# A change to a kernel

A Trainium2 kernel in raw Bass. Each change is traced through the code before it is run; then its result is given, and at the end why.

## The inputs

From the reference program:

~~~python
D_MODEL = 1024
BATCH = 1
SEQ = 1024
DEPTH = 2
EPS_RMS = 1e-6
EPS_LN = 1e-5
CONV_K = 4
CHUNK = 128
SSD_HEADS = 16
SSD_HEAD_DIM = 64
D_SSD = SSD_HEADS * SSD_HEAD_DIM
SSD_GROUPS = 2
SSD_STATE = 64
XBC = D_SSD + 2 * SSD_GROUPS * SSD_STATE
SGU_GROUPS = 8
SGU_CH = 128
D_SGU = SGU_GROUPS * SGU_CH
IN_COLS = D_SSD + XBC + SSD_HEADS + 2 * D_SGU
MIX_OUT = D_SSD + D_SGU
LRU_WIDTH = D_MODEL
LRU_HEADS = 8
LRU_BW = LRU_WIDTH // LRU_HEADS
LRU_C = 8.0
MOE_GROUPS = 4
EXPERTS_PER_GROUP = 8
N_EXPERTS = MOE_GROUPS * EXPERTS_PER_GROUP
TOP_K = 2
D_EXPERT = 512
DISPATCH_BLOCK = 128
N_EVEN = (DEPTH + 1) // 2
N_ODD = DEPTH // 2
kernel_name = "hybrid_ssd_sgu_rglru_hmoe"
~~~

The reference program's inputs, by name, type and shape:

~~~text
x: float32 [1, 1024, 1024]
norm_mix: float32 [2, 1024]
norm_ffn: float32 [2, 1024]
norm_final: float32 [1024]
ev_w_in: float32 [1, 1024, 4368]
ev_conv_w: float32 [1, 4, 1280]
ev_conv_b: float32 [1, 1280]
ev_dt_bias: float32 [1, 16]
ev_a_log: float32 [1, 16]
ev_d_skip: float32 [1, 16]
ev_ssd_norm: float32 [1, 1024]
ev_ln_v_g: float32 [1, 1024]
ev_ln_v_b: float32 [1, 1024]
ev_spatial_w: float32 [1, 8, 128, 128]
ev_spatial_b: float32 [1, 8, 128]
ev_w_out: float32 [1, 2048, 1024]
od_w_in: float32 [1, 1024, 2048]
od_conv_w: float32 [1, 4, 1024]
od_conv_b: float32 [1, 1024]
od_w_a: float32 [1, 8, 128, 128]
od_b_a: float32 [1, 1024]
od_w_i: float32 [1, 8, 128, 128]
od_b_i: float32 [1, 1024]
od_lam: float32 [1, 1024]
od_w_out: float32 [1, 1024, 1024]
moe_w_group: float32 [2, 1024, 4]
moe_b_group: float32 [2, 4]
moe_w_expert: float32 [2, 1024, 32]
moe_b_expert: float32 [2, 32]
moe_w1: float32 [2, 32, 1024, 512]
moe_w3: float32 [2, 32, 1024, 512]
moe_w2: float32 [2, 32, 512, 1024]
~~~

## The kernel

This version passes the check below. Parts that the changes do not touch are left out, as marked.

~~~python
from contextlib import ExitStack
import numpy as np
import concourse.bass as bass
from concourse import mybir
F32 = mybir.dt.float32
F32R = mybir.dt.float32r
BF16 = mybir.dt.bfloat16
I32 = mybir.dt.int32
U32 = mybir.dt.uint32
ALU = mybir.AluOpType
ACT = mybir.ActivationFunctionType
AX = mybir.AxisListType.X
P = 128
T = 1024
D = 1024
MT = T // P
KD = D // P
H = 16
HP = 64
SG = 2
# ... lines 21 to 23 left out
XBC0, DT0, U0, V0 = 1024, 2304, 2320, 3344
XTILES = 10
NE, EG, GE = 32, 4, 8
F = 512
LRU_C = 8.0
BLK = 128
OVF = (2 * T) // BLK - 1
YROWS = (NE + OVF) * BLK
EPS_RMS, EPS_LN = 1e-6, 1e-5
BIG = 1e30
# ... lines 34 to 47 stand in the diff
NORM_MIX0, LN_G, LN_B, SSD_NORM, NORM_FFN0, NORM_MIX1, NORM_FFN1, NORM_FINAL = range(8)
class Chain:
    def __init__(self, eng, sem):
        self.eng, self.sem, self.n = eng, sem, 0
    def add(self, ins):
        self.n += 1
        ins.then_inc(self.sem, 1)
    def wait(self):
        self.eng.wait_ge(self.sem, self.n)
    def step(self, ins):
        self.add(ins)
        self.wait()
def trunk(nc, A, out):
    with ExitStack() as ctx:
        base = (nc.sbuf_base + 63) // 64 * 64
        place = [base]
# ... lines 64 to 68 left out
        def at(name, shape, dtype, offset):
            return nc.alloc_sbuf_tensor_at(name, shape, dtype, offset=offset)
        def sem(name):
            return ctx.enter_context(nc.semaphore(name))
        r_at = region(65536)
        r_raw = region(16384)
        r_whi = region(32768)
        r_wlo = region(32768)
        r_v = region(32768)
        ATH = at("act_t_hi", [P, KD, T], F32R, r_at)
        ATL = at("act_t_lo", [P, KD, T], F32R, r_at + 32768)
        WRAW = at("w_raw", [P, 2, 4, 512], F32, r_raw)
        WHI = at("w_hi", [P, 4, 4, 512], F32R, r_whi)
        WLO = at("w_lo", [P, 4, 4, 512], F32R, r_wlo)
        V = at("wide", [P, MT, D], F32, r_v)
# ... lines 84 to 91 left out
        SIL = at("moe_silu", [P, F], F32, r_v + 28672)
# ... lines 93 to 106 stand in the diff
        CONST = small("const", [P, 5 * P + 64])
        IDENT, UINC, USTR, IOTA, ONES = (CONST[:, P * i:P * (i + 1)] for i in range(5))
# ... lines 109 to 112 left out
        IDENTB, NEGB = CBF[:, 0:P], CBF[:, P:2 * P]
# ... lines 114 to 120 stand in the diff
        RSTD = small("rstd", [P, 56])
# ... lines 122 to 138 left out
        UT = [scratch("uz", f"t{i}", [P, 512]) for i in range(2)]
# ... lines 140 to 143 left out
        BCT = [scratch("ssd", n, [P, T]) for n in ("bt", "ct")]
        DT = scratch("ssd", "dt", [P, MT, H])
        ADT = scratch("ssd", "adt", [P, MT, H])
        CACC = [scratch("ssd", f"conv{i}", [P, T]) for i in range(2)]
        o_c = plans["ssd"] - 8192 + r_s
# ... lines 149 to 157 stand in the diff
        LOG = scratch("moe", "logits", [P, MT, EG + NE])
# ... lines 159 to 183 left out
        XRC = [scratch("lru", "xr", [P, T]), GAM[1]]
# ... lines 185 to 189 left out
        OXG = at("ovf_xg", [P, D], F32, r_v + 8192)
# ... lines 191 to 193 left out
        OGT = at("ovf_gt", [P, 4, P], F32, r_v + 20480)
# ... lines 195 to 201 stand in the diff
        HD = nc.dram_tensor("scratch_h", [T, D], F32).ap()
        YB = nc.dram_tensor("scratch_yb", [YROWS, D], F32).ap()
        phase_s = sem("phase_finished")
        const_in, vec_in, wsp_in, wr_in = sem("const_in"), sem("vectors_in"), sem("spatial_w_in"), sem("router_w_in")
        gain_in = [sem("gain_in0"), sem("gain_in1")]
        dve_ch, act_ch, pool_ch = sem("dve_chain"), sem("act_chain"), sem("pool_chain")
        dve_loop = [sem("ovf_pos_set0"), sem("ovf_pos_set1")]
        raw_in = [sem(f"raw_in{i}") for i in range(12)]
        w_hi_done, w_lo_done, pass_done = sem("w_hi_done"), sem("w_lo_done"), sem("pass_done")
        step_mm, step_use = sem("step_products"), sem("step_consumed")
        n_sq, n_ms, n_rstd, n_h = sem("norm_sq"), sem("norm_ms"), sem("norm_rstd"), sem("norm_h")
# ... lines 213 to 220 stand in the diff
        zero_st = sem("zeros_stored")
        r_mm, r_log = sem("router_products"), sem("router_logits")
        m_hi, m_lo, m_unit = sem("moe_hi"), sem("moe_lo"), sem("moe_unit_used")
        m_xtr, m_xhi, m_xlo = sem("moe_x_turned"), sem("moe_x_hi"), sem("moe_x_lo")
        m_silu, m_gmul, m_gtr = sem("moe_silu"), sem("moe_gated"), sem("moe_g_turned")
        m_ghi, m_glo, m_yev = sem("moe_g_hi"), sem("moe_g_lo"), sem("moe_y_out_of_psum")
# ... lines 227 to 240 left out
        dve_chain = Chain(nc.vector, dve_ch)
        def finished(eng, k):
            eng.drain().then_inc(phase_s, 1)
            eng.wait_ge(phase_s, 4 * k)
        def rows(t, m):
            return t[m * P:(m + 1) * P, :]
# ... lines 247 to 253 stand in the diff
            nc.scalar.activation(h, x, ACT.Square, accum_out=SS[:, q:q + 1]).then_inc(n_sq, 1)
        def dve_mean(dve, q):
            dve.wait_ge(n_sq, sq_index(q))
            nc.vector.tensor_scalar(MS[:, q:q + 1], SS[:, q:q + 1], 1.0 / D, EPS_RMS, ALU.mult, ALU.add).then_inc(n_ms, 1)
# ... lines 258 to 260 left out
        def dve_scale(dve, q, x, h, gain):
            dve.wait_ge(n_rstd, q + 1)
            nc.vector.scalar_tensor_tensor(out=h, in0=x, scalar=RSTD[:, q:q + 1], in1=gain, op0=ALU.mult,
                                           op1=ALU.mult).then_inc(n_h, 1)
# ... lines 265 to 277 left out
        def act_turn_hi(act, ti, m):
            for hb in range(2):
                act.wait_ge(n_tr, 2 * ti + hb + 1)
                nc.scalar.activation(ATH[:, 4 * hb:4 * hb + 4, m * P:(m + 1) * P],
                                     PS[:, 6 + hb, :].rearrange("p (c t) -> p c t", c=4), ACT.Copy).then_inc(n_hi, 1)
        def dve_turn_lo(dve, ti, m):
            for hb in range(2):
                dve.wait_ge(n_hi, 2 * ti + hb + 1)
# ... lines 286 to 299 stand in the diff
            w = SLICES[s][3]
            for h in range(2):
                act.wait_ge(raw_in[h], mixer_raw(s))
                if s >= 2:
                    act.wait_ge(pass_done, s - 1)
                nc.scalar.activation(WHI[:, 2 * (s % 2) + h, :, 0:w], WRAW[:, h, :, 0:w], ACT.Copy).then_inc(w_hi_done, 1)
        def dve_split(dve, s):
            w = SLICES[s][3]
            for h in range(2):
                dve.wait_ge(w_hi_done, 2 * s + h + 1)
                slot = 2 * (s % 2) + h
                nc.vector.tensor_tensor(WLO[:, slot, :, 0:w], WRAW[:, h, :, 0:w], WHI[:, slot, :, 0:w].bitcast(F32),
                                        ALU.subtract).then_inc(w_lo_done, 1)
        def three(o, lh, ll, rh, rl, first, last):
            nc.tensor.matmul(o, lh, rh, start=first, stop=False)
            nc.tensor.matmul(o, lh, rl, start=False, stop=False)
            return nc.tensor.matmul(o, ll, rh, start=False, stop=last)
        def pe_token_step(pe, s, m, u, u0):
            if m == 0:
                pe.wait_ge(w_lo_done, 2 * s + 2)
            if u - u0 >= 4:
                pe.wait_ge(step_use, u - 3)
            bank = (u - u0) % 4
            for k in range(KD):
                slot, c = 2 * (s % 2) + k // 4, k % 4
                mm = three(PS[:, bank, :], ATH[:, k, m * P:(m + 1) * P], ATL[:, k, m * P:(m + 1) * P],
                           WHI[:, slot, c, :], WLO[:, slot, c, :], k == 0, k == KD - 1)
            mm.then_inc(step_mm, 1)
        def pe_pass_end(s):
            nc.tensor.drain().then_inc(pass_done, 1)
        def pe_chan_step(pe, s, j, u, u0):
# ... lines 331 to 335 left out
            for nh in range(2):
                for k in range(KD):
                    slot, c = 2 * (s % 2) + k // 4, k % 4
# ... lines 339 to 344 left out
        def head_bc(t, m, n):
            return t[:, m, :].unsqueeze(2).to_broadcast([P, H, n])
# ... lines 347 to 380 left out
        def dve_phase0(dve):
# ... lines 382 to 393 left out
            nc.vector.tensor_copy(IDENTB, IDENT)
            nc.vector.tensor_scalar(NEGB, UINC, -1.0, BIG, ALU.add, ALU.mult)
        def pool_phase0(pool):
# ... lines 397 to 408 stand in the diff
                pe.wait_ge(n_h, m + 1)
                pe_turn(pe, m, HTILE[m % 2])
            pe.wait_ge(vec_in, 16 * VEC_DMAS)
            nc.tensor.transpose(PS[:, 5, 0:CV_N], V[0:CV_N, 0, 0:P], IDENT[0:CV_N, 0:CV_N]).then_inc(p_tok, 1)
# ... lines 413 to 478 left out
        def pe_spatial(pe, m):
            pe.wait_ge(n_h, Q_LN + m + 1)
            for hb in range(2):
                pe.wait_ge(d_tok, 2 + 2 * (m - 1) + hb + 1 if m else 2)
                for g in range(4):
                    mm = nc.tensor.matmul(PS[:, 4 + hb, g * P:(g + 1) * P], WSPT[:, 4 * hb + g, :],
                                          V[:, m, (4 * hb + g) * P:(4 * hb + g + 1) * P], start=True, stop=True)
                mm.then_inc(p_tok, 1)
# ... lines 487 to 493 stand in the diff
            for n in range(2):
                act_split(act, S_U + n + 1)
                for m in range(MT):
                    u = U_U + 8 * n + m
                    act.wait_ge(step_mm, u + 1)
# ... lines 499 to 510 left out
        def pool_phase2(pool):
            for n in range(2):
                for m in range(MT):
                    pool.wait_ge(d_tok, D_U + 8 * n + m + 1)
                    pool.dma_start(rows(YG, m)[:, n * 512:(n + 1) * 512], V[:, m, n * 512:(n + 1) * 512])\
                        .then_inc(tile_st[0], 16)
            pool.wait_ge(tile_st[0], 16 * 16)
        def pe_phase2(pe):
            for n in range(2):
# ... lines 520 to 564 stand in the diff
                    continue
# ... lines 566 to 569 left out
                act.wait_ge(step_mm, U_X + j + 1)
                if j >= 5:
                    act.wait_ge(p_tok, P_X + 1 + 2 * (j - 4))
                nc.scalar.activation(acc[:], two_banks(2 * (j % 2)), ACT.Identity, bias=COLV[:, CV_CB + t:CV_CB + t + 1],
# ... lines 574 to 579 stand in the diff
            return A_X + (2 * j + 2 if j < 2 else 6 if j == 3 else 2 * j + 2)
        def act_softplus(act):
            act.wait_ge(d_tok, D_X + 1)
            nc.scalar.activation(SP2, SP1, ACT.Exp, scale=-1.0).then_inc(a_tok, 1)
            nc.scalar.activation(HROW[:, 1, :], HROW[:, 1, :], ACT.Exp).then_inc(a_tok, 1)
        def log1p_of(ch, u, z, w):
# ... lines 586 to 592 left out
                ch.step(nc.vector.tensor_scalar(u, u, 2.0 / c, None, ALU.add))
# ... lines 594 to 605 stand in the diff
                    dve.wait_ge(p_tok, P_X + 1)
                    ch.step(nc.vector.tensor_tensor(DT[:], PS[:, 4, 0:MT * H].rearrange("p (m h) -> p m h", m=MT),
                                                    HROW[:, 0, :].unsqueeze(1).to_broadcast([P, MT, H]), ALU.add))
                    dt = DT[:].rearrange("p m h -> p (m h)")
                    nc.vector.scalar_tensor_tensor(out=SP1, in0=dt, scalar=-1.0, in1=dt, op0=ALU.mult, op1=ALU.max).then_inc(d_tok, 1)
# ... lines 611 to 621 left out
                src = two_banks(2 * (j % 2))
                for tap in (2, 1, 0):
# ... lines 624 to 629 left out
                    else:
# ... lines 631 to 642 stand in the diff
            pe.wait_ge(step_use, U_X + 1)
            for nh in range(2):
                for k in range(KD):
                    slot, c = k // 4, k % 4
# ... lines 647 to 650 left out
            for j in range(3, 12):
# ... lines 652 to 661 left out
                if j >= 4:
                    i = j - 1
                    pe.wait_ge(a_tok, a_count(i))
                    for hb in range(2):
                        if i == 3:
                            pe.wait_ge(d_tok, D_X + 1)
                        else:
                            pe.wait_ge(d_tok, D_X + 1 + 2 * (i - 4) + hb + 1)
                        for q in range(4):
                            m = 4 * hb + q
# ... lines 672 to 711 stand in the diff
                                              start=True, stop=True)
# ... lines 713 to 735 stand in the diff
            act.wait_ge(d_tok, D_S + 1)
            for t in (ECL, ECS):
# ... lines 738 to 751 stand in the diff
            dve.wait_ge(gain_in[1], 32)
            dve.wait_ge(p_tok, P_S + 1)
            ch.add(nc.vector.memset(STATE[:], 0.0))
            ch.add(nc.vector.tensor_copy(CSC[:].rearrange("p m h -> p (m h)"), PS[:, 0, 0:P]))
            ch.add(nc.vector.tensor_copy(ECL[:].rearrange("p m h -> p (m h)"), PS[:, 1, 0:P]))
            ch.wait()
            ch.step(nc.vector.tensor_copy(ECS[:], CSC[:]))
            nc.vector.tensor_tensor(DEC[:], ECL[:], CSC[:], ALU.subtract).then_inc(d_tok, 1)
# ... lines 760 to 766 stand in the diff
                xs = V[:, m, :].rearrange("p (h n) -> p h n", h=H)
# ... lines 768 to 805 stand in the diff
                pool_rstd(pool, Q_SSD + m)
        def sp_router_w(sp, layer):
            if layer:
                sp.wait_ge(r_mm, 8)
            sp.dma_start(WR[:, :, 0:EG], A["moe_w_group"][layer].rearrange("(c p) g -> p c g", p=P)).then_inc(wr_in, 16)
            sp.dma_start(WR[:, :, EG:], A["moe_w_expert"][layer].rearrange("(c p) g -> p c g", p=P)).then_inc(wr_in, 16)
        def sp_residual(sp, layer, n):
            src = A["x"][0] if layer == 0 else X2
            for m in range(MT):
                j = 8 * n + m
                if j >= 2:
                    sp.wait_ge(step_use, (U_O if layer else U_A) + j - 1)
                sp.dma_start(RES[m % 2][:], rows(src, m)[:, n * 512:(n + 1) * 512]).then_inc(res_in[m % 2], 16)
        def res_count(layer, j):
# ... lines 820 to 846 stand in the diff
                pe.wait_ge(n_lo, 2 * (T_SGU + m) + 2)
                pe_token_step(pe, 11, m, U_A + 16 + m, U_A)
            pe_pass_end(11)
            pe_last_pass(pe, 0, 12, U_A + 24, U_A)
# ... lines 851 to 914 left out
        def act_phase6(act):
            act_split(act, 10)
            act_split(act, 11)
            for m in range(MT):
                act.wait_ge(step_mm, U_A + 8 + m + 1)
                act_turn_hi(act, T_SGU + m, m)
            act_split(act, 12)
            act_last_pass(act, 0, U_A + 24)
        def dve_phase6(dve):
# ... lines 924 to 930 left out
            def add(n, m):
                u = U_A + 16 + 8 * n + m
                dve.wait_ge(step_mm, u + 1)
                sl = V[:, m, n * 512:(n + 1) * 512]
                nc.vector.tensor_tensor(sl, PS[:, (u - U_A) % 4, :], sl, ALU.add).then_inc(step_use, 1)
# ... lines 936 to 940 left out
        def pool_phase6(pool):
            pool_last_pass(pool, 0, U_A + 24)
# ... lines 943 to 950 left out
        def pe_route(pe, layer):
            pe.wait_ge(d_tok, D_R[layer] + 2)
            for i in range(MT - 1):
                nc.tensor.matmul(PS[:, 0, (i + 1) * NE:MT * NE].rearrange("p (m e) -> p m e", e=NE), ONES,
                                 MM[:, i, :].unsqueeze(1).to_broadcast([P, MT - 1 - i, NE]), start=(i == 0), stop=False,
                                 skip_group_check=True)
# ... lines 957 to 1236 left out
            def step(i, par):
                e = 2 * i + par if isinstance(i, int) else NE
                lo(i, par, 0)
                lo(i, par, 1)
                if e >= 1:
                    gate(i, par)
                x_lo(i, par)
                lo(i, par, 2)
                lo(i, par, 3)
                if e >= 1:
                    g_lo(i, par)
                    lo(i, par, 4)
                    lo(i, par, 5)
# ... lines 1250 to 1307 left out
        def pool_ovf(pool, layer):
            def body(s):
                pool.wait_ge(o_v[layer], s * 6 + (OV_B + 2))
                pool.sem_inc(gather_go, 1)
                pool.indirect_dma_start(out=OXG[:], out_offset=None, in_=HD[:, :],
                                        in_offset=bass.IndirectOffsetOnAxis(ap=OIDX[:, 0:1], axis=0)).then_inc(o_xg[layer], 16)
                pool.wait_ge(o_yst[layer], s * 16 + 16)
            ovf_loop(pool, body)
# ... lines 1316 to 1344 left out
        def act_ovf(act, layer):
            def body(s):
                act.wait_ge(o_p[layer], s * 5 + (OP_B + 3))
                nc.scalar.activation(OSIL[:], PS[:, 0, :], ACT.Silu).then_inc(o_a[layer], 1)
            ovf_loop(act, body)
        def dve_ovf(dve, layer):
# ... lines 1351 to 1451 left out
        def lru_n(t, i):
# ... lines 1453 to 1459 stand in the diff
                sp_slice(sp, s)
# ... lines 1461 to 1522 left out
        def dve_phase11(dve):
# ... lines 1524 to 1533 left out
            for j in range(2 * KD + 1):
                if j in (4, 8, 12):
                    dve_split(dve, S_I + 1 + j // 4)
                if KD <= j < 2 * KD:
                    t = j - KD
                    dve.wait_ge(l_a, ident_n(t))
                    src, acc = two_banks(2 * (j % 2)), XRC[t % 2]
# ... lines 1541 to 1549 left out
                if j > KD:
# ... lines 1551 to 1553 left out
                    dve.wait_ge(step_use, U_I + KD + t + 1)
# ... lines 1555 to 1557 left out
                    ch.step(nc.vector.tensor_tensor(ig, ig, th, ALU.mult))
# ... lines 1559 to 1565 stand in the diff
        def pe_phase12(pe):
            pe.wait_ge(l_lo, KD)
            for m in range(MT):
                pe_token_step(pe, S_O, m, U_O + m, U_O)
            pe_pass_end(S_O)
            pe_last_pass(pe, 1, S_O + 1, U_O + 8, U_O)
        def act_phase12(act):
            for k in range(KD):
                nc.scalar.activation(ATH[:, k, :], V[:, k, :], ACT.Copy).then_inc(l_hi, 1)
            act_split(act, S_O + 1)
            act_last_pass(act, 1, U_O + 8)
        def dve_phase12(dve):
            for k in range(KD):
                dve.wait_ge(l_hi, k + 1)
                nc.vector.tensor_tensor(ATL[:, k, :], V[:, k, :], ATH[:, k, :].bitcast(F32), ALU.subtract).then_inc(l_lo, 1)
            for m in range(MT):
                if m == 1:
                    dve_split(dve, S_O + 1)
                dve_add_res(dve, 1, m, 0, U_O + m, U_O)
            dve_last_pass(dve, 1, U_O + 8, lambda m: dve_add_res(dve, 1, m, 1, U_O + 8 + m, U_O))
        def pool_phase12(pool):
            pool_last_pass(pool, 1, U_O + 8)
        @block.sync
        def _(sp):
# ... lines 1590 to 1596 stand in the diff
            for layer in range(2):
                if layer:
# ... lines 1599 to 1610 stand in the diff
            act_phase0(act)
            finished(act, 1)
            act_phase1(act)
# ... lines 1614 to 1642 stand in the diff
            finished(dve, 1)
            dve_phase1(dve)
# ... lines 1645 to 1673 stand in the diff
            finished(pool, 1)
            pool_phase1(pool)
# ... lines 1676 to 1701 stand in the diff
            finished(pe, 1)
            pe_phase1(pe)
# ... lines 1704 to 1732 stand in the diff
    c[:, 0:P] = np.eye(P)
# ... lines 1734 to 1756 left out
~~~

## The check

Each version is built for the chip and then run in the instruction-level simulator with its race detector on. The run must end, and the outputs must be finite and agree with the reference within bounds. A version can fail by a data race, a semaphore race, a deadlock, NaN or inf, wrong values, a read of memory that it has not written, or a refusal by the build. The simulator fills memory that was never written with NaN and refuses most reads of bytes that still belong to an earlier tile.

## Change 1, to the kernel above

~~~diff
--- before.py
+++ after.py
@@ -34,14 +34,14 @@
 SLICES = (
     [("ev_w_in", 0, V0, 512), ("ev_w_in", 0, V0 + 512, 512),
      ("ev_w_in", 0, U0, 512), ("ev_w_in", 0, U0 + 512, 512),
+     ("ev_w_in", 0, XBC0 + 1024, 272), ("ev_w_in", 0, XBC0, 512), ("ev_w_in", 0, XBC0 + 512, 512),
      ("ev_w_in", 0, 0, 512), ("ev_w_in", 0, 512, 512),
-     ("ev_w_in", 0, XBC0 + 1024, 272), ("ev_w_in", 0, XBC0, 512), ("ev_w_in", 0, XBC0 + 512, 512),
      ("ev_w_out", 0, 0, 512), ("ev_w_out", 0, 512, 512),
      ("ev_w_out", 1024, 0, 512), ("ev_w_out", 1024, 512, 512)]
     + [("od_w_in", 0, c, 512) for c in (0, 512, 1024, 1536)]
     + [("od_w_out", 0, 0, 512), ("od_w_out", 0, 512, 512)]
 )
-S_V, S_U, S_Z, S_X2, S_X0, S_A, S_B, S_I, S_O = 0, 2, 4, 6, 7, 9, 11, 13, 17
+S_V, S_U, S_X2, S_X0, S_Z, S_A, S_I, S_O = 0, 2, 4, 5, 7, 9, 13, 17
 N_SL0 = 13
 CV_CW, CV_CB, CV_SB = 0, 40, 50
 CV_OW, CV_OB, CV_BA, CV_BI, CV_LAM, CV_N = 58, 90, 98, 106, 114, 122
@@ -93,14 +93,8 @@
         GAT = at("moe_gated", [P, F], F32, r_v + 30720)
         CX = [at(f"comb_x{i}", [P, D], F32, r_v + 4096 * i) for i in range(4)]
         CY = [at(f"comb_y{i}", [P, D], F32, r_v + 16384 + 4096 * i) for i in range(4)]
-        XD = at("ssd_xd", [P, H, HP], F32, r_whi)
-        XDD = at("ssd_xdd", [P, H, HP], F32, r_whi + 4096)
-        EX = [at(f"ssd_e{i}", [P, 4, P], F32, r_whi + 8192 + 2048 * i) for i in range(2)]
-        STATE = at("ssd_state", [P, 8, HP], F32, r_whi + 12288)
-        BM = at("ssd_b", [P, P], F32, r_whi + 14336)
-        ZS = [at(f"ssd_z{i}", [P, D], F32, r_wlo + 4096 * i) for i in range(2)]
-        YT = at("ssd_t", [P, H, HP], F32, r_wlo + 8192)
-        YS = at("ssd_y", [P, H, HP], F32, r_wlo + 12288)
+        EX = [at(f"ssd_e{i}", [P, 4, P], F32, r_raw + 8192 + 2048 * i) for i in range(2)]
+        ZS = at("ssd_z", [P, D], F32, r_raw + 12288)
         def small(name, shape, dtype=F32):
             n = int(np.prod(shape[1:])) * (2 if dtype == BF16 else 4)
             return at(name, shape, dtype, region(n))
@@ -114,7 +108,10 @@
         COLV = small("colvecs", [P, CV_N])
         HROW = small("head_rows", [P, 3, H])
         RB = small("router_bias", [P, 2, EG + NE])
+        BM = at("ssd_b", [P, P], F32, place[0])
         WR = small("router_w", [P, KD, EG + NE])
+        XDD = at("ssd_xdd", [P, H, HP], F32, place[0])
+        ECL = at("ssd_ecl", [P, MT, H], F32, place[0])
         GAM = [small(f"gain{i}", [P, D]) for i in range(2)]
         SS = small("ss", [P, 56])
         MS = small("ms", [P, 56])
@@ -149,9 +146,9 @@
         CSC = at("ssd_cs", [P, MT, H], F32, o_c)
         DEC = at("ssd_dec", [P, MT, H], F32, o_c + 512)
         ECS = at("ssd_ecs", [P, MT, H], F32, o_c + 1024)
-        ECL = at("ssd_ecl", [P, MT, H], F32, o_c + 1536)
-        ECL2 = at("ssd_ecl2", [P, MT, 8], F32, o_c + 2048)
-        NCL = at("ssd_ncl", [P, MT, H], F32, o_c + 2560)
+        ECL2 = at("ssd_ecl2", [P, MT, 8], F32, o_c + 1536)
+        XD = at("ssd_xd", [P, H, HP], F32, o_c + 1792)
+        STATE = at("ssd_state", [P, 8, HP], F32, o_c + 5888)
         RES = [scratch("moe", f"res{i}", [P, 512]) for i in range(2)]
         HM = [scratch("moe", f"h{i}", [P, D]) for i in range(2)]
         HTF = scratch("moe", "ht", [P, KD, P])
@@ -195,7 +192,6 @@
         OY = at("ovf_y", [P, D], F32, r_v + 22528)
         OIDX = at("ovf_idx", [P, 1], I32, r_v + 26624)
         PS = ctx.enter_context(nc.psum_tensor("psum", [P, 8, 512], F32))
-        ZD = nc.dram_tensor("scratch_z", [T, D], F32).ap()
         YG = nc.dram_tensor("scratch_ysgu", [T, D], F32).ap()
         XM = nc.dram_tensor("scratch_xmid", [T, D], F32).ap()
         X2 = nc.dram_tensor("scratch_x2", [T, D], F32).ap()
@@ -213,8 +209,7 @@
         n_tr, n_hi, n_lo = sem("tile_turned"), sem("turned_hi"), sem("turned_lo")
         x_in = [sem("x_in0"), sem("x_in1")]
         tile_st = [sem("tile_stored0"), sem("tile_stored1")]
-        z_st = [sem("z_stored0"), sem("z_stored1")]
-        z_in = [sem("z_in0"), sem("z_in1")]
+        yg_in = [sem("ysgu_in0"), sem("ysgu_in1")]
         res_in = [sem("residual_in0"), sem("residual_in1")]
         a_tok, d_tok, p_tok, g_tok = sem("act_step"), sem("dve_step"), sem("pe_step"), sem("pool_step")
         h_st, xm_st = [sem("h_stored0"), sem("h_stored1")], sem("xmid_stored")
@@ -247,7 +242,7 @@
         Q_MIX0, Q_LN, Q_SSD, Q_FFN, Q_MIX1, Q_FIN = 0, 8, 16, (24, 40), 32, 48
         T_MIX0, T_SSD, T_SGU, T_FFN, T_MIX1 = 0, 8, 16, (24, 40), 32
         L_OF = {0: 0, 8: 8, 16: 16, 32: 24}
-        U_V, U_U, U_Z, U_X, U_A, U_I, U_O = 0, 16, 32, 48, 59, 91, 107
+        U_V, U_U, U_X, U_A, U_I, U_O = 0, 16, 32, 43, 75, 91
         def sq_index(q):
             return q + 1 if q < 8 else q - 7
         def act_square(q, x, h):
@@ -286,14 +281,16 @@
                 sl = (slice(None), slice(4 * hb, 4 * hb + 4), slice(m * P, (m + 1) * P))
                 nc.vector.tensor_tensor(ATL[sl], PS[:, 6 + hb, :].rearrange("p (c t) -> p c t", c=4),
                                         ATH[sl].bitcast(F32), ALU.subtract).then_inc(n_lo, 1)
-        def sp_slice(sp, s):
+        def sp_half_slice(sp, s, h):
             name, r0, c0, w = SLICES[s]
             src = A[name][0, r0:r0 + D, c0:c0 + w].rearrange("(h c p) n -> h p c n", p=P, c=4)
+            sp.dma_start(WRAW[:, h, :, 0:w], src[h]).then_inc(raw_in[h], 16)
+        def sp_slice(sp, s):
             for h in range(2):
                 n = 2 * s + h
                 if n >= 2:
                     sp.wait_ge(w_lo_done, n - 1)
-                sp.dma_start(WRAW[:, h, :, 0:w], src[h]).then_inc(raw_in[h], 16)
+                sp_half_slice(sp, s, h)
         def mixer_raw(s):
             return 16 * (s + 1 + (16 if s >= N_SL0 else 0))
         def act_split(act, s):
@@ -397,12 +394,6 @@
             pool.wait_ge(const_in, 16)
             for m in range(MT):
                 pool_rstd(pool, m)
-            nc.gpsimd.memset(V[:, 1, :], 0.0).then_inc(g_tok, 1)
-            pool.wait_ge(g_tok, 1)
-            for b in range(OVF):
-                r0 = (NE + b) * BLK
-                pool.dma_start(YB[r0:r0 + BLK, :], V[:, 1, :]).then_inc(zero_st, 16)
-            pool.wait_ge(zero_st, 16 * OVF)
         def pe_phase0(pe):
             pe.wait_ge(const_in, 16)
             for m in range(MT):
@@ -487,7 +478,6 @@
         def sp_phase2(sp):
             sp.wait_ge(n_h, Q_LN + MT)
             sp.dma_start(GAM[1][:], A["ev_ssd_norm"].to_broadcast([P, D])).then_inc(gain_in[1], 16)
-            sp.dma_start(GAM[0][:], A["norm_ffn"][0:1, :].to_broadcast([P, D])).then_inc(gain_in[0], 16)
             for s in (3, 4):
                 sp_slice(sp, s)
         def act_phase2(act):
@@ -520,45 +510,16 @@
                 for m in range(MT):
                     pe_token_step(pe, S_U + n, m, U_U + 8 * n + m, U_U)
                 pe_pass_end(S_U + n)
-        def sp_phase3(sp):
-            for s in (5, 6):
-                sp_slice(sp, s)
-        def act_phase3(act):
-            for n in range(2):
-                act_split(act, S_Z + n + 1)
-                for m in range(MT):
-                    j = 8 * n + m
-                    act.wait_ge(step_mm, U_Z + j + 1)
-                    if j >= 2:
-                        act.wait_ge(z_st[m % 2], 16 * (j // 2))
-                    nc.scalar.activation(UT[m % 2][:], PS[:, j % 4, :], ACT.Silu).then_inc(step_use, 1)
-        def dve_phase3(dve):
-            for n in range(2):
-                dve_split(dve, S_Z + n + 1)
-        def pool_phase3(pool):
-            for j in range(16):
-                n, m = divmod(j, 8)
-                pool.wait_ge(step_use, U_Z + j + 1)
-                pool.dma_start(rows(ZD, m)[:, n * 512:(n + 1) * 512], UT[m % 2][:]).then_inc(z_st[m % 2], 16)
-            for i in range(2):
-                pool.wait_ge(z_st[i], 16 * 8)
-        def pe_phase3(pe):
-            for n in range(2):
-                for m in range(MT):
-                    pe_token_step(pe, S_Z + n, m, U_Z + 8 * n + m, U_Z)
-                pe_pass_end(S_Z + n)
         def sp_phase4(sp):
-            for s in (7, 8, 9):
+            for s in (5, 6, 7, 8):
                 sp_slice(sp, s)
         CH_OF = {0: 8, 1: 9, **{3 + i: i for i in range(8)}}
         A_X = 0
         def act_phase4(act):
-            act_split(act, 7)
+            act_split(act, 5)
             for j in range(11):
-                if j == 3:
-                    act_split(act, 8)
-                if j == 7:
-                    act_split(act, 9)
+                if j in (3, 7):
+                    act_split(act, 6 if j == 3 else 7)
                 if j == 2:
                     act.wait_ge(step_mm, U_X + 3)
                     nc.scalar.activation(CACC[0][0:H, :], two_banks(0)[0:H], ACT.Copy).then_inc(step_use, 1)
@@ -574,6 +535,7 @@
                                      scale=COLV[:, CV_CW + 30 + t:CV_CW + 31 + t]).then_inc(a_tok, 1)
                 act.wait_ge(step_use, U_X + j + 1)
                 nc.scalar.activation(acc[:], acc[:], ACT.Silu).then_inc(a_tok, 1)
+            act_split(act, 8)
         P_X = 19
         D_X = D_U + 16
         def a_count(j):
@@ -594,12 +556,10 @@
             ch.step(nc.vector.tensor_tensor(u, u, z, ALU.mult))
         def dve_phase4(dve):
             ch = dve_chain
-            dve_split(dve, 7)
+            dve_split(dve, 5)
             for j in range(11):
-                if j == 3:
-                    dve_split(dve, 8)
-                if j == 7:
-                    dve_split(dve, 9)
+                if j in (3, 7):
+                    dve_split(dve, 6 if j == 3 else 7)
                 if j == 2:
                     continue
                 if j == 4:
@@ -631,12 +591,20 @@
                         ins.then_inc(step_use, 1)
                 if j >= 4:
                     dve_xs(dve, j - 1)
+            dve_split(dve, 8)
             dve_xs(dve, 10)
         def dve_xs(dve, j):
             for hb in range(2):
                 dve.wait_ge(p_tok, P_X + 1 + 2 * (j - 3) + hb + 1)
                 nc.vector.tensor_copy(V[:, 4 * hb:4 * hb + 4, (j - 3) * P:(j - 2) * P],
                                       PS[:, 4 + hb, :].rearrange("p (m c) -> p m c", m=4)).then_inc(d_tok, 1)
+        def pool_phase4(pool):
+            nc.gpsimd.memset(GAM[0][:], 0.0).then_inc(g_tok, 1)
+            pool.wait_ge(g_tok, 1)
+            for b in range(OVF):
+                r0 = (NE + b) * BLK
+                pool.dma_start(YB[r0:r0 + BLK, :], GAM[0][:]).then_inc(zero_st, 16)
+            pool.wait_ge(zero_st, 16 * OVF)
         def pe_phase4(pe):
             for j in range(2):
                 pe_chan_step(pe, S_X2, j, U_X + j, U_X)
@@ -672,40 +640,48 @@
                             mm = nc.tensor.transpose(PS[:, 4 + hb, q * P:(q + 1) * P], CACC[i % 2][:, m * P:(m + 1) * P], IDENT)
                         mm.then_inc(p_tok, 1)
         P_S, D_S, A_S = P_X + 17, D_X + 17, A_X + 6 + 16
-        PPC, DPC, APC = 11, 13, 4
+        PPC, DPC, APC = 13, 13, 7
         P_S1, D_S1, A_S1 = P_S + 1, D_S + 2, A_S + 1
+        PC_CB, PC_DEC, PC_Z, PC_YO, PC_YD, PC_ST = 1, (2, 3, 7, 10), (4, 8), 5, (6, 9, 11, 12), 13
+        DC_XDD, DC_BM, DC_DIFF, DC_SC, DC_ST, DC_Y = 2, 3, (4, 6, 8, 10), (5, 7, 9, 11), 12, 13
+        AC_EXP, AC_Z, AC_SILU = (1, 2, 4, 6), (3, 5), 7
         def sp_phase5(sp):
+            sp.wait_ge(w_lo_done, 2 * S_A - 1)
+            sp_half_slice(sp, S_A, 0)
             sp.wait_ge(phase_s, 4 * 5)
-            for m in range(MT):
-                if m >= 2:
-                    sp.wait_ge(d_tok, D_S1 + DPC * (m - 2) + 12)
-                sp.dma_start(ZS[m % 2][:], rows(ZD, m)).then_inc(z_in[m % 2], 16)
-        def zs_count(m):
-            return 16 * (m // 2 + 1)
+            sp_half_slice(sp, S_A, 1)
         def pe_phase5(pe):
             adt = ADT[:].rearrange("p m h -> p (m h)")
             nc.tensor.matmul(PS[:, 0, 0:P], UINC, adt, start=True, stop=True)
             nc.tensor.matmul(PS[:, 1, 0:P], ONES, adt, start=True, stop=True).then_inc(p_tok, 1)
-            for m in range(MT):
-                d0 = D_S1 + DPC * m
+            pe.wait_ge(w_lo_done, 2 * S_A)
+            for m in range(MT):
+                d0, a0 = D_S1 + DPC * m, A_S1 + APC * m
                 t = slice(m * P, (m + 1) * P)
-                pe.wait_ge(d_tok, d0)
-                nc.tensor.matmul(PS[:, 4, 0:P], BCT[0][0:64, t], BCT[1][0:64, t], start=True, stop=True)
-                nc.tensor.transpose(PS[:, 4, 256:256 + P], BCT[0][:, t], IDENT)
-                nc.tensor.matmul(PS[:, 5, 0:P], BCT[0][64:128, t], BCT[1][64:128, t], start=True, stop=True).then_inc(p_tok, 1)
+                pe.wait_ge(d_tok, d0 - DPC + DC_SC[3] if m else d0)
+                for g in range(SG):
+                    nc.tensor.matmul(PS[:, 4, g * P:(g + 1) * P], BCT[0][64 * g:64 * g + 64, t], BCT[1][64 * g:64 * g + 64, t],
+                                     start=True, stop=True)
+                nc.tensor.transpose(PS[:, 4, 2 * P:3 * P], BCT[0][:, t], IDENT).then_inc(p_tok, 1)
                 if m >= 2:
                     pe.wait_ge(n_lo, 2 * (T_SSD + m - 2) + 2)
                     pe.wait_ge(n_hi, 2 * (T_SSD + m - 2) + 2)
                 def decay_rows(q):
                     for i in range(4):
                         nc.tensor.matmul(PS[:, 6 + q % 2, i * P:(i + 1) * P],
-                                              ADT[:, m, 4 * q + i:4 * q + i + 1].to_broadcast([P, P]), UINC,
-                                              start=(i == 0), stop=False, skip_group_check=True)
+                                         ADT[:, m, 4 * q + i:4 * q + i + 1].to_broadcast([P, P]), UINC,
+                                         start=(i == 0), stop=False, skip_group_check=True)
                     mm = nc.tensor.matmul(PS[:, 6 + q % 2, :], IDENTB, NEGB.unsqueeze(1).to_broadcast([P, 4, P]),
                                           start=False, stop=True, skip_group_check=True)
                     mm.then_inc(p_tok, 1)
+                def z_half(n):
+                    for k in range(KD):
+                        slot, c = 2 * ((S_Z + n) % 2) + k // 4, k % 4
+                        mm = three(PS[:, 5, :], ATH[:, k, t], ATL[:, k, t], WHI[:, slot, c, :], WLO[:, slot, c, :],
+                                   k == 0, k == KD - 1)
+                    mm.then_inc(p_tok, 1)
                 def y_diag(q):
-                    pe.wait_ge(d_tok, d0 + 5 + 2 * q)
+                    pe.wait_ge(d_tok, d0 + DC_SC[q])
                     for i in range(4):
                         h = 4 * q + i
                         mm = nc.tensor.matmul(PS[:, h // 8, (h % 8) * HP:(h % 8 + 1) * HP], EX[q % 2][:, i, :], XD[:, h, :],
@@ -713,23 +689,32 @@
                     mm.then_inc(p_tok, 1)
                 decay_rows(0)
                 decay_rows(1)
+                if m:
+                    pe.wait_ge(d_tok, d0 - DPC + DC_ST)
+                z_half(0)
+                pe.wait_ge(d_tok, d0)
                 for g in range(SG):
                     mm = nc.tensor.matmul(PS[:, 2 + g, :], BCT[1][64 * g:64 * g + 64, t],
                                           STATE[64 * g:64 * g + 64].rearrange("p h n -> p (h n)"), start=True, stop=True)
                 mm.then_inc(p_tok, 1)
                 y_diag(0)
                 decay_rows(2)
+                pe.wait_ge(a_tok, a0 + AC_Z[0])
+                z_half(1)
                 y_diag(1)
                 decay_rows(3)
                 y_diag(2)
                 y_diag(3)
+                pe.wait_ge(a_tok, a0 + AC_Z[1])
                 for g in range(SG):
-                    mm = nc.tensor.matmul(PS[64 * g:64 * g + 64, 4, :], BM[:, 64 * g:64 * g + 64],
+                    mm = nc.tensor.matmul(PS[64 * g:64 * g + 64, 5, :], BM[:, 64 * g:64 * g + 64],
                                           XDD[:, 8 * g:8 * g + 8, :].rearrange("p h n -> p (h n)"), start=True, stop=True)
                 mm.then_inc(p_tok, 1)
                 if m:
                     pe.wait_ge(n_h, Q_SSD + m)
                     pe_turn(pe, T_SSD + m - 1, V[:, m - 1, :])
+            pe_pass_end(S_Z)
+            pe_pass_end(S_Z + 1)
             pe.wait_ge(n_h, Q_SSD + MT)
             pe_turn(pe, T_SSD + MT - 1, V[:, MT - 1, :])
         def act_phase5(act):
@@ -738,14 +723,28 @@
                 nc.scalar.activation(t[:], t[:], ACT.Exp)
             nc.scalar.activation(DEC[:], DEC[:], ACT.Exp).then_inc(a_tok, 1)
             for m in range(MT):
-                d0 = D_S1 + DPC * m
-                for q in range(4):
-                    act.wait_ge(d_tok, d0 + 4 + 2 * q)
+                d0, p0, a0 = D_S1 + DPC * m, P_S1 + PPC * m, A_S1 + APC * m
+                def exp(q):
+                    act.wait_ge(d_tok, d0 + DC_DIFF[q])
                     nc.scalar.activation(EX[q % 2][:], EX[q % 2][:], ACT.Exp).then_inc(a_tok, 1)
+                def z_copy(n):
+                    act.wait_ge(p_tok, p0 + PC_Z[n])
+                    nc.scalar.activation(ZS[:, n * 512:(n + 1) * 512], PS[:, 5, :], ACT.Copy).then_inc(a_tok, 1)
+                exp(0)
+                exp(1)
+                if m:
+                    act.wait_ge(n_sq, sq_index(Q_SSD + m - 1))
+                z_copy(0)
+                exp(2)
+                z_copy(1)
+                exp(3)
+                act.wait_ge(a_tok, a0 + AC_Z[1])
+                nc.scalar.activation(ZS[:], ZS[:], ACT.Silu).then_inc(a_tok, 1)
                 if m:
                     act_turn_hi(act, T_SSD + m - 1, m - 1)
-                act.wait_ge(d_tok, d0 + 12)
-                act_square(Q_SSD + m, YS[:].rearrange("p h n -> p (h n)"), V[:, m, :])
+                act.wait_ge(d_tok, d0 + DC_Y)
+                act_square(Q_SSD + m, V[:, m, :], ZS[:])
+            act_split(act, S_A)
             act_turn_hi(act, T_SSD + MT - 1, MT - 1)
         def dve_phase5(dve):
             ch = dve_chain
@@ -760,7 +759,6 @@
             dve.wait_ge(a_tok, A_S1)
             ch.step(nc.vector.tensor_copy(ECL2[0:64], ECL[0:64, :, 0:8]))
             nc.vector.tensor_copy(ECL2[64:128], ECL[64:128, :, 8:16]).then_inc(d_tok, 1)
-            flat = lambda t: t[:].rearrange("p h n -> p (h n)")
             for m in range(MT):
                 d0, p0, a0 = D_S1 + DPC * m, P_S1 + PPC * m, A_S1 + APC * m
                 dve.wait_ge(d_tok, d0)
@@ -768,38 +766,38 @@
                 nc.vector.tensor_tensor(XD[:], xs, head_bc(DT, m, HP), ALU.mult).then_inc(d_tok, 1)
                 dve.wait_ge(d_tok, d0 + 1)
                 nc.vector.tensor_tensor(XDD[:], XD[:], head_bc(DEC, m, HP), ALU.mult).then_inc(d_tok, 1)
-                dve.wait_ge(p_tok, p0 + 1)
-                nc.vector.tensor_copy(BM[:], PS[:, 4, 256:256 + P]).then_inc(d_tok, 1)
-                if m:
-                    dve_scale(dve, Q_SSD + m - 1, flat(YS), V[:, m - 1, :], GAM[1][:])
-                r_at = (2, 3, 6, 8)
+                dve.wait_ge(p_tok, p0 + PC_CB)
+                nc.vector.tensor_copy(BM[:], PS[:, 4, 2 * P:3 * P]).then_inc(d_tok, 1)
                 for q in range(4):
                     e = EX[q % 2]
-                    dve.wait_ge(p_tok, p0 + r_at[q])
+                    dve.wait_ge(p_tok, p0 + PC_DEC[q])
                     nc.vector.tensor_tensor(e[:], PS[:, 6 + q % 2, :].rearrange("p (i t) -> p i t", i=4),
                                             CSC[:, m, 4 * q:4 * q + 4].unsqueeze(2).to_broadcast([P, 4, P]),
                                             ALU.subtract).then_inc(d_tok, 1)
-                    dve.wait_ge(a_tok, a0 + q + 1)
-                    nc.vector.tensor_tensor(e[:], e[:], PS[:, 4 + q // 2, 0:P].unsqueeze(1).to_broadcast([P, 4, P]),
+                    if q == 0 and m:
+                        dve_scale(dve, Q_SSD + m - 1, V[:, m - 1, :], V[:, m - 1, :], GAM[1][:])
+                    dve.wait_ge(a_tok, a0 + AC_EXP[q])
+                    g = q // 2
+                    nc.vector.tensor_tensor(e[:], e[:], PS[:, 4, g * P:(g + 1) * P].unsqueeze(1).to_broadcast([P, 4, P]),
                                             ALU.mult).then_inc(d_tok, 1)
+                ch.step(nc.vector.tensor_tensor(STATE[:], STATE[:], ECL2[:, m, :].unsqueeze(2).to_broadcast([P, 8, HP]),
+                                                ALU.mult))
+                dve.wait_ge(p_tok, p0 + PC_ST)
+                nc.vector.tensor_tensor(STATE[:], STATE[:], PS[:, 5, :].rearrange("p (h n) -> p h n", n=HP),
+                                        ALU.add).then_inc(d_tok, 1)
+                yo = PS[:, 2:4, :].rearrange("p b (h n) -> p (b h) n", n=HP)
+                yd = PS[:, 0:2, :].rearrange("p b (h n) -> p (b h) n", n=HP)
+                ch.add(nc.vector.tensor_tensor(XD[:], xs, HROW[:, 2, :].unsqueeze(2).to_broadcast([P, H, HP]), ALU.mult))
+                ch.step(nc.vector.tensor_tensor(xs, yo, head_bc(ECS, m, HP), ALU.mult))
+                ch.step(nc.vector.tensor_tensor(xs, yd, xs, ALU.add))
+                ch.step(nc.vector.tensor_tensor(xs, xs, XD[:], ALU.add))
+                dve.wait_ge(a_tok, a0 + AC_SILU)
+                nc.vector.tensor_tensor(V[:, m, :], V[:, m, :], ZS[:], ALU.mult).then_inc(d_tok, 1)
                 if m:
                     dve_turn_lo(dve, T_SSD + m - 1, m - 1)
-                dve.wait_ge(p_tok, p0 + 10)
-                yo = PS[:, 2:4, :].rearrange("p b (h n) -> p (b h) n", n=HP)
-                yd = PS[:, 0:2, :].rearrange("p b (h n) -> p (b h) n", n=HP)
-                ch.step(nc.vector.tensor_tensor(YT[:], yo, head_bc(ECS, m, HP), ALU.mult))
-                ch.step(nc.vector.tensor_tensor(YS[:], yd, YT[:], ALU.add))
-                ch.step(nc.vector.tensor_tensor(YT[:], xs, HROW[:, 2, :].unsqueeze(2).to_broadcast([P, H, HP]), ALU.mult))
-                ch.step(nc.vector.tensor_tensor(YS[:], YS[:], YT[:], ALU.add))
-                dve.wait_ge(z_in[m % 2], zs_count(m))
-                nc.vector.tensor_tensor(flat(YS), flat(YS), ZS[m % 2][:], ALU.mult).then_inc(d_tok, 1)
-                ch.step(nc.vector.tensor_tensor(STATE[:], STATE[:], ECL2[:, m, :].unsqueeze(2).to_broadcast([P, 8, HP]),
-                                                ALU.mult))
-                dve.wait_ge(p_tok, p0 + 11)
-                nc.vector.tensor_tensor(STATE[:], STATE[:], PS[:, 4, :].rearrange("p (h n) -> p h n", n=HP),
-                                        ALU.add).then_inc(d_tok, 1)
                 dve_mean(dve, Q_SSD + m)
-            dve_scale(dve, Q_SSD + MT - 1, flat(YS), V[:, MT - 1, :], GAM[1][:])
+            dve_scale(dve, Q_SSD + MT - 1, V[:, MT - 1, :], V[:, MT - 1, :], GAM[1][:])
+            dve_split(dve, S_A)
             dve_turn_lo(dve, T_SSD + MT - 1, MT - 1)
         def pool_phase5(pool):
             for m in range(MT):
@@ -820,27 +818,27 @@
             return 16 * (8 * layer + j // 2 + 1)
         def sp_phase6(sp):
             sp_slice(sp, 10)
+            sp.dma_start(GAM[0][:], A["norm_ffn"][0:1, :].to_broadcast([P, D])).then_inc(gain_in[0], 16)
             sp_router_w(sp, 0)
-            sp.wait_ge(phase_s, 4 * 6)
             sp_residual(sp, 0, 0)
             sp_slice(sp, 11)
             for m in range(MT):
                 if m >= 2:
                     sp.wait_ge(n_tr, 2 * (T_SGU + m - 1))
-                sp.dma_start(HM[m % 2][:], rows(YG, m)).then_inc(z_in[m % 2], 16)
+                sp.dma_start(HM[m % 2][:], rows(YG, m)).then_inc(yg_in[m % 2], 16)
                 j = 8 + m
                 sp.wait_ge(step_use, U_A + j - 1)
                 sp.dma_start(RES[m % 2][:], rows(A["x"][0], m)[:, 512:1024]).then_inc(res_in[m % 2], 16)
             sp_slice(sp, 12)
         def yg_count(m):
-            return 16 * (4 + m // 2 + 1)
+            return 16 * (m // 2 + 1)
         def pe_phase6(pe):
             for m in range(MT):
                 pe_token_step(pe, 9, m, U_A + m, U_A)
             pe_pass_end(9)
             for m in range(MT):
                 pe_token_step(pe, 10, m, U_A + 8 + m, U_A)
-                pe.wait_ge(z_in[m % 2], yg_count(m))
+                pe.wait_ge(yg_in[m % 2], yg_count(m))
                 pe_turn(pe, T_SGU + m, HM[m % 2])
             pe_pass_end(10)
             for m in range(MT):
@@ -1453,7 +1451,7 @@
             return min(t + 2, KD) + 5 * t + i
         def sp_phase11(sp):
             sp_slice(sp, 14)
-            sp.wait_ge(phase_s, 4 * 11)
+            sp.wait_ge(phase_s, 4 * 10)
             for t in range(4):
                 sp_gate_w(sp, t)
             for s in (15, 16, 17):
@@ -1559,7 +1557,7 @@
                     ch.step(nc.vector.tensor_tensor_scan(th, a, ig, 0.0, ALU.mult, ALU.add))
                     nc.vector.tensor_tensor(V[:, t, :], th, V[:, t, :], ALU.mult).then_inc(l_v, 1)
         def sp_phase12(sp):
-            sp.wait_ge(phase_s, 4 * 12)
+            sp.wait_ge(phase_s, 4 * 11)
             sp.dma_start(GAM[0][:], A["norm_ffn"][1:2, :].to_broadcast([P, D])).then_inc(gain_in[0], 16)
             for n in range(2):
                 sp_residual(sp, 1, n)
@@ -1590,7 +1588,6 @@
             sp_phase0(sp)
             sp_phase1(sp)
             sp_phase2(sp)
-            sp_phase3(sp)
             sp_phase4(sp)
             sp_phase5(sp)
             sp_phase6(sp)
@@ -1599,12 +1596,12 @@
                     sp_phase11(sp)
                     sp_phase12(sp)
                 sp_moe_prefetch(sp, layer)
-                sp.wait_ge(phase_s, 4 * (8 + 6 * layer))
+                sp.wait_ge(phase_s, 4 * (7 + 6 * layer))
                 sp_moe(sp, layer)
                 sp_ovf(sp, layer)
                 if layer == 0:
                     sp_slice(sp, S_I)
-                sp.wait_ge(phase_s, 4 * (10 + 6 * layer))
+                sp.wait_ge(phase_s, 4 * (9 + 6 * layer))
                 sp_combine(sp, layer)
         @block.scalar
         def _(act):
@@ -1614,29 +1611,27 @@
             finished(act, 2)
             act_phase2(act)
             finished(act, 3)
-            act_phase3(act)
+            act_phase4(act)
             finished(act, 4)
-            act_phase4(act)
+            act_phase5(act)
             finished(act, 5)
-            act_phase5(act)
+            act_phase6(act)
             finished(act, 6)
-            act_phase6(act)
-            finished(act, 7)
             for layer in range(2):
                 if layer:
                     act_phase11(act)
+                    finished(act, 11)
+                    act_phase12(act)
                     finished(act, 12)
-                    act_phase12(act)
-                    finished(act, 13)
                 act_route(act, layer)
+                finished(act, 7 + 6 * layer)
+                act_moe(act, layer)
                 finished(act, 8 + 6 * layer)
-                act_moe(act, layer)
+                act_ovf(act, layer)
                 finished(act, 9 + 6 * layer)
-                act_ovf(act, layer)
-                finished(act, 10 + 6 * layer)
                 act_combine(act, layer)
                 if layer == 0:
-                    finished(act, 11)
+                    finished(act, 10)
         @block.vector
         def _(dve):
             dve_phase0(dve)
@@ -1645,29 +1640,27 @@
             finished(dve, 2)
             dve_phase2(dve)
             finished(dve, 3)
-            dve_phase3(dve)
+            dve_phase4(dve)
             finished(dve, 4)
-            dve_phase4(dve)
+            dve_phase5(dve)
             finished(dve, 5)
-            dve_phase5(dve)
+            dve_phase6(dve)
             finished(dve, 6)
-            dve_phase6(dve)
-            finished(dve, 7)
             for layer in range(2):
                 if layer:
                     dve_phase11(dve)
+                    finished(dve, 11)
+                    dve_phase12(dve)
                     finished(dve, 12)
-                    dve_phase12(dve)
-                    finished(dve, 13)
                 dve_route(dve, layer)
+                finished(dve, 7 + 6 * layer)
+                dve_moe(dve, layer)
                 finished(dve, 8 + 6 * layer)
-                dve_moe(dve, layer)
+                dve_ovf(dve, layer)
                 finished(dve, 9 + 6 * layer)
-                dve_ovf(dve, layer)
-                finished(dve, 10 + 6 * layer)
                 dve_combine(dve, layer)
                 if layer == 0:
-                    finished(dve, 11)
+                    finished(dve, 10)
         @block.gpsimd
         def _(pool):
             pool_phase0(pool)
@@ -1676,26 +1669,25 @@
             finished(pool, 2)
             pool_phase2(pool)
             finished(pool, 3)
-            pool_phase3(pool)
+            pool_phase4(pool)
             finished(pool, 4)
+            pool_phase5(pool)
             finished(pool, 5)
-            pool_phase5(pool)
+            pool_phase6(pool)
             finished(pool, 6)
-            pool_phase6(pool)
-            finished(pool, 7)
             for layer in range(2):
                 if layer:
+                    finished(pool, 11)
+                    pool_phase12(pool)
                     finished(pool, 12)
-                    pool_phase12(pool)
-                    finished(pool, 13)
+                finished(pool, 7 + 6 * layer)
+                pool_moe(pool, layer)
                 finished(pool, 8 + 6 * layer)
-                pool_moe(pool, layer)
+                pool_ovf(pool, layer)
                 finished(pool, 9 + 6 * layer)
-                pool_ovf(pool, layer)
-                finished(pool, 10 + 6 * layer)
                 pool_combine(pool, layer)
                 if layer == 0:
-                    finished(pool, 11)
+                    finished(pool, 10)
         @block.tensor
         def _(pe):
             pe_phase0(pe)
@@ -1704,29 +1696,27 @@
             finished(pe, 2)
             pe_phase2(pe)
             finished(pe, 3)
-            pe_phase3(pe)
+            pe_phase4(pe)
             finished(pe, 4)
-            pe_phase4(pe)
+            pe_phase5(pe)
             finished(pe, 5)
-            pe_phase5(pe)
+            pe_phase6(pe)
             finished(pe, 6)
-            pe_phase6(pe)
-            finished(pe, 7)
             for layer in range(2):
                 if layer:
                     pe_phase11(pe)
+                    finished(pe, 11)
+                    pe_phase12(pe)
                     finished(pe, 12)
-                    pe_phase12(pe)
-                    finished(pe, 13)
                 pe_route(pe, layer)
+                finished(pe, 7 + 6 * layer)
+                pe_moe(pe, layer)
                 finished(pe, 8 + 6 * layer)
-                pe_moe(pe, layer)
+                pe_ovf(pe, layer)
                 finished(pe, 9 + 6 * layer)
-                pe_ovf(pe, layer)
-                finished(pe, 10 + 6 * layer)
                 pe_combine(pe, layer)
                 if layer == 0:
-                    finished(pe, 11)
+                    finished(pe, 10)
 def constants():
     c = np.zeros((P, 5 * P + 64), np.float32)
     r = np.arange(P)
~~~

### Trace

1. The diff, in its order.
   - `SLICES`: x/B/C/dt weights take slices 4 to 6, z weights take 7 and 8. `S_*` is renumbered and `S_A = 9` stays.
   - Buffers: `EX` and `ZS` move to `r_raw + 8192` and `r_raw + 12288`. `BM` overlays `WR`. `XDD` and `ECL` overlay `GAM[0]`. `XD`, `STATE` and `ECL2` go to `o_c`. `YS`, `YT`, `NCL` and `ZD` go.
   - Semaphores: `z_st` and `z_in` go and `yg_in` comes. `U_*` is renumbered.
   - `sp_half_slice` is split out of `sp_slice`.
   - The zero-fill of `YB` moves from phase 0 to `pool_phase4`, out of `GAM[0]`. The `norm_ffn` load moves to `sp_phase6`.
   - Phase 3 is removed. Phase 4 loads slices 5 to 8 and splits 5 to 8.
   - Phase 5 computes z in bank 5, with new token tables, and loads and splits slice 9.
   - Phase 6 uses `yg_in`. All `finished` numbers from 4 on, and most `phase_s` waits, change.

2. Slices and slots. `z_half(0)` uses slots 2*((7+0)%2)+k//4, so 2 and 3; `z_half(1)` uses 0 and 1. `act_split(7)` writes slots 2 and 3, `act_split(8)` slots 0 and 1. Split 8 waits `pass_done >= 7`, which needs passes 0 to 6. Its place after j = 10 follows the last ACT token that PE needs for its last transposes. DVE runs `dve_xs(9)` before `dve_split(dve, 8)`, so PE is not held by it either. The pass-end lines of phase 4 are left out; the printed order shows no cycle here.

3. Space at `o_c`: `ECL2` 1536 to 1792, `XD` 1792 to 5888, `STATE` 5888 to 7936, under the 8192 reserved. `ECL` and `XDD` share an address, since `at` does not advance `place[0]`. Is `ECL` read after `XDD` is written? Its last reader is `nc.vector.tensor_copy(ECL2[64:128], ECL[64:128, :, 8:16]).then_inc(d_tok, 1)`, which brings `d_tok` to D_S+2 = `D_S1`. The loop begins with `dve.wait_ge(d_tok, d0)` at that value, so the alias is ordered.

4. `GAM[0]` in phase 4: pool writes zeros, waits `g_tok`, issues the stores, then `pool.wait_ge(zero_st, 16 * OVF)` before `finished(pool, 4)`. `ECL` is written only in phase 5. Whether `g_tok` has an earlier increment is in lines left out.

5. Token tables. PE per m: scores 1, decays 2 and 3, z 4, state product 5, diagonal 6, decay 7, z 8, diagonal 9, decay 10, diagonals 11 and 12, state update 13. This matches `PC_*` and `PPC = 13`. DVE: XD 1, XDD 2, BM 3, pairs 4 to 11, state 12, y 13. ACT: exps 1, 2, 4, 6, z copies 3 and 5, silu 7. All three match.

6. Bank 5 for m = 0: `z_half(0)`, ACT copy (token 3), PE waits `a0 + AC_Z[0]`, `z_half(1)`, copy (token 5), PE waits `a0 + AC_Z[1]`, state product, DVE add after `PC_ST`. At m = 1, `pe.wait_ge(d_tok, d0 - DPC + DC_ST)` precedes the next z product. Bank 4: the m = 1 scores wait for `DC_SC[3]` of m = 0, after the BM copy and all score multiplies. Both are closed. Banks 6 and 7 at m = 2 wait for `n_lo` and `n_hi` of tile 0; at m = 7, of tile 5.

7. `EX[0]` is rewritten for q = 2 after `PC_DEC[2]` = 7, which follows diagonal 0 at 6; q = 3 waits 10, after diagonal 1 at 9. `ZS` is rewritten at m only after `n_sq` of m-1. `STATE` is scaled after DVE has waited for token 10, past the state read at 5. `ATH` columns of tile m-1 are written after its transposes, which PE issued behind both z products of that tile. No hazard appears there.

8. The raw buffer. `WRAW[:, 0]` holds bytes 0 to 8191 of `r_raw`, `WRAW[:, 1]` bytes 8192 to 16383. `EX` and `ZS` fill the second half exactly. Half 0 of slice 9 loads after `w_lo_done >= 17`, the low part of slice 8, half 0; `EX` and `ZS` are not touched. Half 1 must wait until `EX` and `ZS` are done: `sp.wait_ge(phase_s, 4 * 5)` and then `sp_half_slice(sp, S_A, 1)`.

9. Which point is `phase_s >= 20` now? `finished(eng, k)` increments once per engine and waits 4*k. The new ACT order is: phase 0, 1; phase 1, 2; phase 2, 3; `act_phase4(act)`, `finished(act, 4)`; `act_phase5(act)`, `finished(act, 5)`. So 16 is reached after phase 4, and 20 needs all four engines to have left phase 5. Before the change, 20 was reached before phase 5.

10. Does any engine need half 1 inside phase 5? `act_phase5` ends with `act_split(act, S_A)` and then `act_turn_hi(act, T_SSD + MT - 1, MT - 1)`. `act_split` runs `act.wait_ge(raw_in[h], mixer_raw(s))` for h = 0 and 1. `mixer_raw(9)` = 16*(9+1+0) = 160. Slices 0 to 8 give `raw_in[1]` 9*16 = 144. The missing 16 come from `sp_half_slice(sp, S_A, 1)` alone; the next mixer load, slice 10, is in `sp_phase6`, behind it in SP's own stream.

11. Is there a way out? For h = 0 the count is 160 from the early half load, and `pass_done >= 8` is met by the first `pe_pass_end` after the PE loop, so ACT passes h = 0. At h = 1 ACT waits for 160 with 144 there. SP waits for `phase_s` 20. ACT's fifth increment sits in `finished(act, 5)`, behind the blocked wait, so `phase_s` can reach at most 19. DVE is also held: `dve_split(dve, S_A)` for h = 1 waits `w_hi_done >= 20`, while ACT has given 19. The cycle is ACT, `raw_in[1]`, SP, `phase_s`, ACT. No printed line breaks it, and `phase_s` is incremented only in `finished`.

12. The remaining places. The `phase_s` numbers that change elsewhere all fall by one: 11 to 10, 12 to 11, 8 to 7, 10 to 9. The removed `sp.wait_ge(phase_s, 4 * 6)` in `sp_phase6` is what the wait for 20 now stands for. `yg_count(m)` = 16*(m//2+1) agrees with the fresh `yg_in` semaphores. The `GAM[0]` and `WR` loads follow the wait for 20, so they would be safe against `XDD` and `BM`.

13. Weighing. The accesses traced in phase 5 are ordered up to its end, and no earlier fault appears in the printed lines. The circular wait of steps 9 to 11 holds on every schedule: the load of slice 9's second half needs phase 5 over, while phase 5 on ACT and DVE needs that load. The forecast is a hang near the end of phase 5.

Verdict before the run: it deadlocks (chance of passing: 3 in 100).

### Result

The version failed with a data race.

~~~text
PsumBankConflict: PSUM bank conflict (core 0): PE WRITE(psum) and the earlier PE WRITE(psum) both use PSUM bank 4, partitions 0-31, and nothing orders them: the earlier instruction is PE instruction #1508 and engine PE is only synchronized with PE instructions through #1507. PSUM collision: two Tensor Engine matmuls from different row tiles (stationary operands at SBUF partitions 0 and 64, tiling mode 64x128) write the same PSUM bank quadrant (partitions 0-127 and 0-127) without ordering. The PE array runs different row tiles of one tiling mode concurrently; on trn2 this is NRT error 1004 (PSUM_COLLISION) at 4 or more fp32 columns per matmul and silently wrong sums at 1-2 columns.
Prior Instruction I-6968 :  PE Matmult wait:S[dve_step]>=53 out=[dt.float32@psum_set+2048:[[4096, 128], [1, 128]]] in=[dt.float32@ssd_ct_116_set:[[1024, 64], [1, 128]], dt.float32@ssd_bt_115_set:[[1024, 64], [1, 128]]] start_tensor_calc=True stop_tensor_calc=True tile_size=(64, 128) tile_position=(0, 0) 
Current Instruction I-6969 :  PE Matmult out=[dt.float32@psum_set+2176:[[4096, 128], [1, 128]]] in=[dt.float32@ssd_ct_116_set+65536:[[1024, 64], [1, 128]], dt.float32@ssd_bt_115_set+65536:[[1024, 64], [1, 128]]] start_tensor_calc=True stop_tensor_calc=True tile_size=(64, 128) tile_position=(64, 0) 
~~~

## Trying a fix

The prior instruction I-6968 (PE #1508) is the score product of `g = 0` at tile position (0, 0), and I-6969 that of `g = 1` at (64, 0). Both use 64x128 tiling and write bank 4, at byte 2048 and 2176 of `psum_set`. PE is synchronized only through #1507. The changed loop `PS[:, 4, g * P:(g + 1) * P]` brought this about; formerly `g = 1` wrote bank 5, which z now needs. Queue order does not separate row tiles, and step 6 of the trace checked readers only. A repair can wait for the first product's completion; a private semaphore leaves `PC_*` and `PPC` alone. The other printed row-tile pair writes banks 2 and 3. Behind this race stands the circular wait of steps 9 to 11, mended as well: `n_sq` marks the last use of `ZS` and `EX`.

~~~diff
--- before.py
+++ after.py
@@ -211,4 +211,5 @@
         tile_st = [sem("tile_stored0"), sem("tile_stored1")]
         yg_in = [sem("ysgu_in0"), sem("ysgu_in1")]
+        score_row = sem("score_row_done")
         res_in = [sem("residual_in0"), sem("residual_in1")]
         a_tok, d_tok, p_tok, g_tok = sem("act_step"), sem("dve_step"), sem("pe_step"), sem("pool_step")
@@ -649,5 +650,5 @@
             sp.wait_ge(w_lo_done, 2 * S_A - 1)
             sp_half_slice(sp, S_A, 0)
-            sp.wait_ge(phase_s, 4 * 5)
+            sp.wait_ge(n_sq, sq_index(Q_SSD + MT - 1))
             sp_half_slice(sp, S_A, 1)
         def pe_phase5(pe):
@@ -660,8 +661,8 @@
                 t = slice(m * P, (m + 1) * P)
                 pe.wait_ge(d_tok, d0 - DPC + DC_SC[3] if m else d0)
-                for g in range(SG):
-                    nc.tensor.matmul(PS[:, 4, g * P:(g + 1) * P], BCT[0][64 * g:64 * g + 64, t], BCT[1][64 * g:64 * g + 64, t],
-                                     start=True, stop=True)
-                nc.tensor.transpose(PS[:, 4, 2 * P:3 * P], BCT[0][:, t], IDENT).then_inc(p_tok, 1)
+                nc.tensor.matmul(PS[:, 4, 0:P], BCT[0][0:64, t], BCT[1][0:64, t], start=True, stop=True)
+                nc.tensor.transpose(PS[:, 4, 2 * P:3 * P], BCT[0][:, t], IDENT).then_inc(score_row, 1)
+                pe.wait_ge(score_row, m + 1)
+                nc.tensor.matmul(PS[:, 4, P:2 * P], BCT[0][64:128, t], BCT[1][64:128, t], start=True, stop=True).then_inc(p_tok, 1)
                 if m >= 2:
                     pe.wait_ge(n_lo, 2 * (T_SSD + m - 2) + 2)
@@ -819,4 +820,5 @@
         def sp_phase6(sp):
             sp_slice(sp, 10)
+            sp.wait_ge(phase_s, 4 * 5)
             sp.dma_start(GAM[0][:], A["norm_ffn"][0:1, :].to_broadcast([P, D])).then_inc(gain_in[0], 16)
             sp_router_w(sp, 0)
~~~

The second row tile starts only after the transpose, and the first tile before it, have completed; token counts stay. `n_sq` reaches `sq_index(23)` = 16 before ACT enters `act_split(act, S_A)`, and that square follows every use of `EX`, so half 1 can load and the cycle opens. The wait for 20 now guards the `GAM[0]`, `WR` and `RES` loads. Remaining risks are one more semaphore, token constants in left-out lines, and later faults the early stop hid. Chance of passing: 77 in 100.

The patched version failed with a data race.

~~~text
RaceCondition: Single-core race (core 0)
WRITE(wide_54) without proper synchronization with prior op READ(wide_54) which is DVE instruction #234, but this WRITE is only synchronized with DVE instructions through #232.
Prior Instruction I-2960 : DVE TensorTensor out=[dt.float32@ssd_xd_125_set:[[1024, 128], [1, 1024]]] in=[dt.float32@wide_54_set:[[8192, 128], [1, 1024]], dt.float32@head_rows_87_set+32:[[48, 128], [1, 16], [0, 64]]] op=AluOpType.mult  update:S[dve_chain]++1
Current Instruction I-2961 : DVE TensorTensor out=[dt.float32@wide_54_set:[[8192, 128], [1, 1024]]] in=[dt.float32@psum_set+1024:[[4096, 128], [1, 1024]], dt.float32@ssd_ecs_123_set:[[128, 128], [1, 16], [0, 64]]] op=AluOpType.mult  update:S[dve_chain]++1
~~~

### A second try, on top of the first

The first fault is gone: the run now passes the score products and stops at one that they hid. The message names two Vector instructions. I-2960, #234, reads `wide_54`, the `xs` slice of `V`, and writes `XD`; I-2961 overwrites the same `xs` bytes with `yo * ECS`. Vector is synchronized with its own work only through #232. The product into `XD` is issued by `ch.add`, which counts it on `dve_chain` without waiting, and the `ch.step` after it waits only behind its own instruction. Change 1 set this off by putting the result into `xs`; formerly `YT` and `YS` took it and `xs` stayed intact. A repair can put a wait between the read and the overwrite. `ch.step` on the first product supplies it and keeps the `dve_chain` count. The other in-place products that follow already wait.

~~~diff
--- before.py
+++ after.py
@@ -789,5 +789,5 @@
                 yo = PS[:, 2:4, :].rearrange("p b (h n) -> p (b h) n", n=HP)
                 yd = PS[:, 0:2, :].rearrange("p b (h n) -> p (b h) n", n=HP)
-                ch.add(nc.vector.tensor_tensor(XD[:], xs, HROW[:, 2, :].unsqueeze(2).to_broadcast([P, H, HP]), ALU.mult))
+                ch.step(nc.vector.tensor_tensor(XD[:], xs, HROW[:, 2, :].unsqueeze(2).to_broadcast([P, H, HP]), ALU.mult))
                 ch.step(nc.vector.tensor_tensor(xs, yo, head_bc(ECS, m, HP), ALU.mult))
                 ch.step(nc.vector.tensor_tensor(xs, yd, xs, ALU.add))
~~~

`ch.step` adds the same one increment and waits for it before `xs` is overwritten, so no token count moves and no new cycle arises. The other reuses in the phase 5 loop (`XD`, `XDD`, `EX`, `ZS`, `STATE`, banks 4 to 7) recount as ordered. Among what stays untested are the end of phase 5, with the `n_sq` wait for half 1 of slice 9, and phase 6 behind it, including counts in left-out lines. Chance of passing: 80 in 100.

The patched version passed the check.

The pass bears out both causes, in the simulator only, not on a chip. The patch cures them and gives up the overlap of the two score products. No run showed the hang or tried the `n_sq` hunk alone. The wait for 20 before the `GAM[0]` load is more order than the printed lines need. In the first cause, "at byte 2048 and 2176" is wrong: these are fp32 elements.

## Why change 1 failed

The Trainium skill's PSUM page decides the race of the score products: different row tiles may not access one bank at the same time, and software must order them. Before the change they wrote separate banks and needed no such order. The page measured error 1004 at 4 or more fp32 columns per matmul; these have 128, so a chip can be expected to raise it. The second fault's rule is the check's: here the overwrite of `xs` needed a wait or an explicit drain behind the earlier read, even though both are on one engine.

The trace in hindsight. Step 6 went wrong. It ordered the next chunk's scores against the DVE reads of bank 4 and called the banks "closed", but did not compare the two PE writes inside one chunk. Step 7 did not set the read of `xs` against its overwrite either, so step 13's statement that no earlier fault appears in the printed lines is false.

Steps 9 to 11 found a hang that the printed lines bear out, though no run reached it. It lies at the end of phase 5, after both races.

To carry over. When a change moves matmuls whose stationary operands start at different partitions (here 0 and 64, K = 64) into one PSUM bank, look for a completion wait between them, even on one queue and with disjoint columns. When it turns a result in place, look for a wait between the last read of the old bytes by an earlier instruction and the overwrite.
